# A change to a kernel

A Trainium2 kernel in raw Bass. Each change is traced through the code before it is run; then its result is given, and at the end why.

## The inputs

From the reference program:

~~~python
D_MODEL = 1024
BATCH = 1
SEQ = 512
DEPTH = 2
D_MIX = D_MODEL
N_DIRS = 2
DN_HEADS = 4
DN_DK = 128
DN_DV = 128
DN_KEY = DN_HEADS * DN_DK
DN_VAL = DN_HEADS * DN_DV
DN_CONV = 5
DN_CHUNK = 64
HY_WIDTH = D_MIX - DN_VAL
HY_ORDER = 2
HY_SHORT = 3
HY_EMB = 33
HY_FILTER_HIDDEN = 64
HY_DIRS = 2
HY_FAST_DECAY_PCT = 0.3
HY_SLOW_DECAY_PCT = 1.5
HY_DECAY_TARGET = 1e-2
D_FF = 2816
RMS_EPS = 1e-6
_O_Q = DN_KEY
_O_K = 2 * DN_KEY
_O_V = _O_K + DN_VAL
_O_Z = _O_V + DN_VAL
_O_B = _O_Z + N_DIRS * DN_HEADS
_O_A = _O_B + N_DIRS * DN_HEADS
D_IN = _O_A + 3 * HY_WIDTH
IN_SPLITS = (_O_Q, _O_K, _O_V, _O_Z, _O_B, _O_A)
N_MIXERS = 2
N_ATTN_LAYERS = (DEPTH + 1) // 2
N_POOL_LAYERS = DEPTH // 2
GRID_W = 64
EPS = 1e-6
HEAD_DIM = 64
N_HEADS = D_MODEL // HEAD_DIM
N_KV_HEADS = 4
GQA_GROUP = N_HEADS // N_KV_HEADS
Q_BLOCK = 128
ROPE_THETA = 10000.0
ROPE_PAIRS = HEAD_DIM // 4
QKV_DIM = (N_HEADS + 2 * N_KV_HEADS) * HEAD_DIM
POOL_WINDOWS = (2, 4, 8, 16)
MEM_LEN = 256
def setup_inputs(seed=0):
    out = dict(first_inputs(seed))
    for name, value in second_inputs(seed + 1).items():
        if name != "x":
            out[name + "_2"] = value
    return out
def setup_inputs(seed=0):
    import zlib
    import numpy as np
    out = dict(_drawn_inputs(seed))
    spreads = {}
    factors = {'ffn1_norm': 2.858,
     'dn_norm': 4.247,
     'hy_f_freq': 7.313,
     'hy_norm': 2.939,
     'ffn2_norm': 4.752,
     'attn_norm_2': 5.619,
     'attn_q_gain_2': 8.0,
     'attn_k_gain_2': 8.0,
     'xattn_norm_2': 7.494,
     'mem_norm_2': 5.213,
     'ffn_conv_b_2': 8.218,
     'pool_norm_2': 2.741,
     'pool_scale_2': 2.694,
     'ffn_norm_2': 3.156}
    for name, (base, spread) in spreads.items():
        noise = np.random.default_rng([zlib.crc32(name.encode()), seed]).standard_normal(out[name].shape)
        drawn = base * np.exp(spread * noise) if base else spread * noise
        out[name] = __import__('jax').numpy.asarray(drawn.astype(out[name].dtype))
    for name, factor in factors.items():
        out[name] = (out[name] * factor).astype(out[name].dtype)
    return out
~~~

## The kernel

This version passes the check below. Parts that the changes do not touch are left out, as marked.

~~~python
import math
from contextlib import ExitStack, contextmanager
import numpy as np
import concourse.bass as bass
from concourse import mybir
F32 = mybir.dt.float32
F32R = mybir.dt.float32r
ACT = mybir.ActivationFunctionType
ALU = mybir.AluOpType
AXIS = mybir.AxisListType
P = 128
T = 512
D = 1024
DEPTH = 2
KD = D // P
# ... lines 16 to 18 left out
HEADS = 4
DIRS = 2
DN_CONV = 5
HY = 512
HYT = HY // P
ORDERS = 2
# ... lines 25 to 28 left out
A_HEADS, A_KV, A_DIM = 16, 4, 64
# ... lines 30 to 32 left out
POOL_WINDOWS = (2, 4, 8, 16)
# ... lines 34 to 43 left out
C2_CONV = 40
N_COLS2 = C2_CONV + NF * 2 * 4
# ... lines 46 to 61 stand in the diff
            self.made[what] = self.sems.enter_context(self.nc.semaphore(f"{self.name}_{what}"))
# ... lines 63 to 88 stand in the diff
    def sem(self, what):
        return self.stage.sem(self.prefix + what)
class Steps:
    def __init__(self, eng, sem):
        self.eng, self.sem, self.count, self.base = eng, sem, 0, 0
    def then_wait(self, ins):
        ins.then_inc(self.sem, 1)
        self.count += 1
        self.eng.wait_ge(self.sem, self.base + self.count)
    @contextmanager
    def loop(self, i, turns, per_turn):
        before, self.base, self.count = self.base + self.count, self.base + self.count + i * per_turn, 0
# ... lines 101 to 109 left out
def product3(nc, out, w_hi, w_lo, x_hi, x_lo, start, stop, on=False):
    nc.tensor.matmul(out, w_hi, x_hi, start=start, stop=False, skip_group_check=on)
# ... lines 112 to 119 stand in the diff
    def __init__(self, nc, ctx, m, name, src, first, slots=(0, 1), kind=None, ahead=AHEAD):
        self.nc, self.m, self.src, self.first, self.slots, self.kind = nc, m, src, first, slots, kind
        self.ahead = ahead
        self.loaded = [ctx.enter_context(nc.semaphore(f"{name}_early{slot}")) for slot in range(2)]
        self.more = [ctx.enter_context(nc.semaphore(f"{name}_more{slot}")) for slot in range(2)] \
            if kind == "heads" else None
    def load(self, sp, S, turns=None):
        for slot in self.slots:
# ... lines 128 to 130 left out
    def load_more(self, sp, S):
        for slot in range(2):
            sp.wait_ge(S.sem("next_split"), slot + 1)
            sp.dma_start(self.m.w_raw[:, slot, :], self.src[self.first + 2 + slot]).then_inc(self.more[slot], 16)
    def split_act(self, act, S, used=None, slot=0):
# ... lines 136 to 140 left out
    def split_dve(self, dve, S, slot=0):
        dve.wait_ge(S.sem("next_hi"), slot + 1)
        self.nc.vector.tensor_tensor(self.m.w_lo[:, slot, :], self.m.w_raw[:, slot, :],
                                     self.m.w_hi[:, slot, :].bitcast(F32), ALU.subtract)\
            .then_inc(S.sem("next_split"), 1)
    def second_act(self, act, S, used=None):
        if self.kind in ("pairs", "rows"):
            self.split_act(act, S, used, 1)
    def second_dve(self, dve, S):
        if self.kind in ("pairs", "rows"):
            self.split_dve(dve, S, 1)
    def products(self, pe, S, mean=None):
# ... lines 153 to 193 stand in the diff
        for slot in range(2):
            S.made[f"w_early{slot}"] = early.loaded[slot]
            if early.more is not None:
                S.made[f"w_loaded{slot}"] = early.more[slot]
    def loads(self, sp, S, src, first, turns, base, width=UNIT):
# ... lines 199 to 203 left out
    def begin_act(self, act, nc, S):
        act.sem_inc(S.sem("w_hi0"), 1)
        if self.early.kind is not None:
            act.sem_inc(S.sem("w_hi1"), 1)
            return
        act.wait_ge(self.early.loaded[1], 16)
        nc.scalar.activation(self.hi[:, 1, :], self.raw[:, 1, :], ACT.Copy).then_inc(S.sem("w_hi1"), 1)
    def begin_dve(self, dve, nc, S):
        dve.sem_inc(S.sem("w_split0"), 1)
        if self.early.kind is not None:
            dve.sem_inc(S.sem("w_split1"), 1)
        else:
            self.split_dve(dve, nc, S, 1, 0)
    def split_act(self, act, nc, S, slot, turn, width=UNIT):
# ... lines 218 to 220 left out
    def split_dve(self, dve, nc, S, slot, turn, width=UNIT):
# ... lines 222 to 229 left out
    last = nc.vector.tensor_tensor(m.ssq[:, :], m.ssq[:, :], m.sq[:, :], ALU.add)
# ... lines 231 to 234 left out
def mean_square(nc, m):
    return nc.tensor.matmul(m.bank[7][:, :], m.mean[:, :], m.ssq[:, :], start=True, stop=True)
def root_act(act, nc, m, S):
    nc.scalar.activation(m.root[:, :], m.bank[7][:, :], ACT.Sqrt, bias=m.eps[:, 0:1]).then_inc(S.sem("rms"), 1)
def inverse_dve(dve, nc, m, S, steps, clear=True):
    dve.wait_ge(S.sem("rms"), 1)
    refine_rsqrt(nc, steps, m.rb[:, :], m.root[:, :], m.bank[7][:, :], m.sq[:, :])
    if clear:
        steps.then_wait(nc.vector.memset(m.ssq[:, :], 0.0))
# ... lines 244 to 249 left out
def hidden_act(act, nc, m, S, d, gain):
    act.wait_ge(S.sem("x_new"), d + 1)
    nc.scalar.activation(m.h_hi[:, d, :], m.x[:, d, :], ACT.Copy, scale=gain(d)).then_inc(S.sem("next_h_hi"), 1)
def hidden_dve(dve, nc, m, S, d, gain):
    dve.wait_ge(S.sem("next_h_hi"), d + 1)
    nc.vector.scalar_tensor_tensor(m.h_lo[:, d, :], m.x[:, d, :], gain(d), m.h_hi[:, d, :].bitcast(F32),
                                   op0=ALU.mult, op1=ALU.subtract).then_inc(S.sem("next_h"), 1)
def residual_dve(dve, nc, m, S, steps, d, psum, scale, gain, free=None):
# ... lines 258 to 260 left out
    if free is not None:
        dve.sem_inc(free, 1)
# ... lines 263 to 268 left out
def pair_pe(pe, nc, m, S, ring, i, base, x_tiles, first=None, free="pair_free", after=None, bank=0, slots=(0, 1)):
    for slot in slots:
        if first is None:
            pe.wait_ge(S.sem(f"w_split{slot}"), i + base + 1)
            pe.wait_ge(S.sem(f"{free}{slot}"), i + base + 1)
        begun = first == "out" or (first == "heads" and slot == 0)
        left = range(KD // 2) if first == "out" else range(HEADS_AHEAD, KD) if begun else range(KD)
        for j, k in [(j, k) for k in range(ring.early.ahead, KD) for j in range(2)] if first == "pairs" and slot == 0 else \
                [(j, k) for j in range(2) for k in left]:
            w_hi, w_lo = ring.tile(slot, j * KD + k)
            last = product3(nc, m.bank[bank + 2 * slot + j][:, :], w_hi, w_lo, *x_tiles(k),
                            start=(k == 0 and not begun), stop=(k == left[-1]))
            if k == left[-1]:
# ... lines 282 to 284 left out
def free_banks(dve, S, free="pair_free"):
    for slot in range(2):
# ... lines 287 to 293 stand in the diff
            if early.more is None:
# ... lines 295 to 297 left out
        def _(pe):
            if renorm is not None:
                mean_square(nc, m).then_inc(S.sem("mean_square"), 1)
# ... lines 301 to 305 left out
        def _(act):
            ring.begin_act(act, nc, S)
            if renorm is not None:
                act.wait_ge(S.sem("mean_square"), 1)
# ... lines 310 to 345 left out
def gated_ffn(nc, m, early, name, w_pair, pair_first, w_down, down_first, scale, own_gain, gain, then, inner=None):
# ... lines 347 to 349 left out
    begun = PLAIN // 2
# ... lines 351 to 357 stand in the diff
        a_hi = S.sb("act_hi", [P, NF, T], F32R)
# ... lines 359 to 396 left out
        def _(pe):
# ... lines 398 to 400 left out
            def summed(n):
# ... lines 402 to 408 left out
            def seven(s, k):
# ... lines 410 to 416 left out
                product(c, *part(t1), summed(0)).then_inc(done, 1)
                pe.wait_ge(S.sem(f"w_split{s}"), k + begun + 1)
                pe.wait_ge(copied, 4 * k + 1)
                product(a, t24_hi[s][:, 0, :], t24_lo[s][:, 0, :], summed(1), start=False).then_inc(done, 1)
# ... lines 421 to 434 left out
            def down(d, b, i, split=False):
                pe.wait_ge(S.sem(f"down_free{b}"), i + 1)
                for slot in range(2):
                    pe.wait_ge(S.sem(f"w_split{slot}"), d + turns + 1)
                    for k in range(half):
# ... lines 440 to 442 left out
                        w_hi, w_lo = ring.tile(slot, k)
# ... lines 444 to 557 left out
        def _(dve):
# ... lines 559 to 723 left out
            steps.then_wait(nc.vector.memset(m.ssq[:, :], 0.0))
# ... lines 725 to 748 left out
def conv_ffn(nc, m, early, name, w_pair, pair_first, w_down, down_first, scale, own_gain, gain, then, conv_column, band_src):
# ... lines 750 to 752 left out
    begun = CONV_PLAIN // 2
# ... lines 754 to 760 stand in the diff
        a_hi = S.sb("act_hi", [P, NF, T], F32R)
# ... lines 762 to 765 left out
        conv_s = m.normed
# ... lines 767 to 804 left out
        def _(pe):
# ... lines 806 to 808 left out
            def summed(n):
# ... lines 810 to 842 left out
            def down(d, b, i, split=False):
                pe.wait_ge(S.sem(f"down_free{b}"), i + 1)
                for slot in range(2):
                    pe.wait_ge(S.sem(f"w_split{slot}"), d + turns + 1)
                    for k in range(half):
# ... lines 848 to 850 left out
                        w_hi, w_lo = ring.tile(slot, k)
# ... lines 852 to 994 left out
        def _(dve):
# ... lines 996 to 1008 left out
            def taps(slot, i, j):
# ... lines 1010 to 1188 left out
def o_region(nc, ctx, m, name):
    m.o_at = (nc.sbuf_base + 31) // 32 * 32
    assert m.o_at % GRID == 0, m.o_at
    m.o_hi = ctx.enter_context(nc.sbuf_tensor(f"{name}_o_hi", [P, KD, T], F32R))
    m.o_lo = ctx.enter_context(nc.sbuf_tensor(f"{name}_o_lo", [P, KD, T], F32R))
class Places:
    def __init__(self, nc, m, name):
        self.nc, self.name, self.at, self.end = nc, name, m.o_at, m.o_at + 2 * KD * T * 4
# ... lines 1197 to 1204 left out
def token_squares_pe(nc, m, ssq, at):
    for t in range(TT):
        last = nc.tensor.matmul(m.bank[7][:, at + t:at + t + 1], ssq[:, t * P:(t + 1) * P], m.inv_d[:, 0:1],
                                start=True, stop=True)
    return last
# ... lines 1210 to 1214 left out
def rows_pe(pe, nc, m, S, ring, turn, banks, x_tile, tiles, waits=None, ahead=0):
    for slot in range(2):
        pe.wait_ge(S.sem(f"w_split{slot}"), turn + 1)
        for t, k4 in [(t, k4) for k4 in range(4) for t in range(tiles)] if slot == 0 else \
# ... lines 1219 to 1226 left out
            w_lo = ring.lo[:, slot, k4 * T:(k4 + 1) * T]
# ... lines 1228 to 1230 left out
            if k4 == 3:
                last.then_inc(S.sem(f"rows{slot}"), 1)
def attention(nc, m, io, early, gain, out_early, then):
# ... lines 1234 to 1245 left out
    def moved_then(i):
        j = PAIRS - 1 if i == A_HEADS + 2 else (i - 5) // 2
# ... lines 1248 to 1254 stand in the diff
            k_s = S.sb("k_s", [P, A_KV, T], F32R)
# ... lines 1256 to 1305 left out
            def _(pe):
                def rows(c, t, slot, first=0, end=4):
                    bank = row_bank(c, t)
                    for k4 in range(first, end):
                        k = 4 * slot + k4
                        tokens, w = slice(t * P, (t + 1) * P), slice(k4 * T, (k4 + 1) * T)
                        last = product3(nc, bank[:, :], m.h_hi[:, k, tokens], m.h_lo[:, k, tokens], ring.hi[:, slot, w],
                                        ring.lo[:, slot, w], start=(k == 0), stop=(k == KD - 1))
                    if end == 4:
                        last.then_inc(S.sem(f"rows{slot}"), 1)
# ... lines 1316 to 1369 left out
                        pe.wait_ge(S.sem("summed"), u - 1)
# ... lines 1371 to 1394 left out
                        pe.wait_ge(S.sem("o_lo"), pair - 1)
# ... lines 1396 to 1422 left out
            def _(act):
                def row_square(n):
# ... lines 1425 to 1430 left out
                    if c == 0:
                        values = row_bank(c, t)[:, 256:512].rearrange("p (k d) -> p k d", k=A_KV)
# ... lines 1433 to 1490 left out
                def summed(h, t):
# ... lines 1492 to 1494 left out
                    nc.scalar.activation(bank[:, :], bank[:, :], ACT.Exp, bias=least[:, u:u + 1], scale=-1.0, accum_out=total[:, u:u + 1]).then_inc(S.sem("summed"), 1)
                def made(h, st):
# ... lines 1497 to 1530 left out
                        act.wait_ge(S.sem("summed"), TT * i + TT)
# ... lines 1532 to 1584 left out
            def _(dve):
# ... lines 1586 to 1682 left out
                for i in range(LAST):
# ... lines 1684 to 1698 left out
                    if (j := moved_then(i)) is not None:
                        dve.wait_ge(S.sem("weighed"), 2 * TT * (j + 1))
                        nc.vector.tensor_copy(m.o_hi[:, j, :], m.bank[6 + j % 2][:, :]).then_inc(S.sem("o_hi"), 1)
                        dve.wait_ge(S.sem("o_hi"), j + 1)
                        nc.vector.tensor_tensor(m.o_lo[:, j, :], m.bank[6 + j % 2][:, :], m.o_hi[:, j, :].bitcast(F32),
                                                ALU.subtract).then_inc(S.sem("o_lo"), 1)
# ... lines 1705 to 1716 left out
def cross_attention(nc, m, io, i, early, gain, out_early, then):
    scale = float(X_DIM) ** -0.5
    mem_gain = column2(m, i, C2_MEM)
    H_T = lambda k: (m.h_hi[:, k, :], m.h_lo[:, k, :])
    with ExitStack() as ctx:
        def sb(name, shape, dtype=F32):
            return ctx.enter_context(nc.sbuf_tensor(f"x{i}_{name}", shape, dtype))
        o_region(nc, ctx, m, f"x{i}")
        q_at = (nc.sbuf_base + 31) // 32 * 32
        q_t = sb("q_t", [P, KD, T])
# ... lines 1727 to 1733 stand in the diff
            mem_hi = place("mem_hi", [P, KD, MEM], F32R)
            lo_at = place.at
# ... lines 1736 to 1762 left out
            def _(pe):
# ... lines 1764 to 1770 stand in the diff
                                        start=(k == 0), stop=(k == KD - 1))
                        if k == KD - 1:
                            last.then_inc(S.sem(f"tiles{slot}"), 1)
                tiles(0, 0, T, H_T, first=True)
                tiles(0, 1, T, H_T)
                if i == 0:
                    pe.wait_ge(S.sem("mem_squares"), 1)
                    token_squares_pe(nc, m, mssq, 0).then_inc(mnorm.sem("mean_square"), 1)
# ... lines 1779 to 1816 left out
                def values(h):
                    pe.wait_ge(S.sem("turned_lo"), 2 * h + 2)
                    for c in range(2):
                        if h == 1:
                            pe.wait_ge(S.sem("o_lo"), c + 1)
                        elif h == 2:
                            pe.wait_ge(S.sem("exp_done"), TT * (h + 1))
                        elif h == 3:
                            pe.wait_ge(S.sem("o_lo"), 2 + c + 1)
                        for st in range(MT):
                            d = slice(h * X_DIM + c * P, h * X_DIM + (c + 1) * P)
                            last = product3(nc, value_bank(h, c)[:, :], v_hi[:, st, d], v_lo[:, st, d],
                                            prob_t[:, h % 2, st, :], prob_t_lo[:, h, st, :],
                                            start=(st == 0), stop=(st == MT - 1))
                        last.then_inc(S.sem("o_done"), 1)
# ... lines 1832 to 1846 left out
                values(1)
                values(2)
                turn_weights(3)
                for j in range(2):
# ... lines 1851 to 1859 stand in the diff
                    for j in range(2):
                        act.wait_ge(S.sem(f"tiles{slot}"), 2 * (turn - 2) + j + 1)
# ... lines 1862 to 1879 left out
                def outputs(h):
                    for c in range(2):
                        act.wait_ge(S.sem("o_done"), 2 * h + c + 1)
                        nc.scalar.activation(m.o_hi[:, 2 * h + c, :], value_bank(h, c)[:, :], ACT.Copy)\
                            .then_inc(S.sem("o_hi"), 1)
                def split_next(turn, slot):
                    act.wait_ge(S.sem(f"tiles{slot}"), 2 * turn + 2)
# ... lines 1887 to 1894 left out
                if i == 0:
                    act.wait_ge(mnorm.sem("mean_square"), 1)
                    token_root_act(act, nc, m, mnorm)
                split_next(1, 0)
                for k in range(KD):
                    act.wait_ge(mnorm.sem("normed"), k + 1)
                    nc.scalar.activation(mem_hi[:, k, :], m.normed[:, k % 2, 0:MEM], ACT.Copy)\
                        .then_inc(mnorm.sem("h_hi"), 1)
                split_next(1, 1)
                for c in range(2):
                    for slot in range(2):
                        act.wait_ge(S.sem(f"rows{slot}"), MT * (c + 1))
# ... lines 1907 to 1916 left out
                out_early.split_act(act, S, (S.sem("tiles0"), 8))
                move_keys(5, 1)
                turned_out(0)
                out_early.split_act(act, S, (S.sem("tiles1"), 8), 1)
# ... lines 1921 to 1931 left out
            def _(dve):
# ... lines 1933 to 1960 left out
                    dve.wait_ge(mnorm.sem("h_hi"), k + 1)
# ... lines 1962 to 1968 left out
                        .then_inc(mnorm.sem("normed"), 1)
# ... lines 1970 to 2005 left out
                def rests(h):
                    for c in range(2):
                        dve.wait_ge(S.sem("o_hi"), 2 * h + c + 1)
                        nc.vector.tensor_tensor(m.o_lo[:, 2 * h + c, :], value_bank(h, c)[:, :],
                                                m.o_hi[:, 2 * h + c, :].bitcast(F32), ALU.subtract)\
                            .then_inc(S.sem("o_lo"), 1)
# ... lines 2012 to 2044 left out
def pool_map_pe(nc, m, g):
    for t in range(TT):
        out = mapped_tile(m, g, t)
        tokens = slice(t * P, (t + 1) * P)
        for c in range(2):
            w = slice((2 * g + c) * 2 * P, (2 * g + c + 1) * 2 * P)
            last = product3(nc, out, m.h_hi[:, 2 * g + c, tokens], m.h_lo[:, 2 * g + c, tokens],
                            m.w_hi[:, 0, w], m.w_lo[:, 0, w], start=(c == 0), stop=(c == 1))
# ... lines 2053 to 2059 stand in the diff
        rows = S.sb("rows", [P, len(POOL_WINDOWS), TT, 2 * P])
        groups = len(POOL_WINDOWS)
# ... lines 2062 to 2066 left out
        def _(pe):
# ... lines 2068 to 2071 left out
            def windowed(g):
                pe.wait_ge(S.sem("scaled"), TT * (g + 1))
                for j in range(2):
# ... lines 2075 to 2079 left out
                    for a, b, blocks in pool_segments():
                        for t in blocks:
                            at = a - (t * P - REACH)
                            last = nc.tensor.matmul(m.bank[WINDOWED[d % 3]][:, a:b], rows[:, g, t, j * P:(j + 1) * P],
                                                    band[:, g, t, at:at + b - a], start=(t == blocks[0]),
                                                    stop=(t == blocks[-1]))
                    last.then_inc(S.sem("windowed"), 1)
# ... lines 2087 to 2094 stand in the diff
            for g in range(groups):
# ... lines 2096 to 2102 left out
        def _(act):
            token_root_act(act, nc, m, S)
            act.wait_ge(S.sem("inverted"), 1)
            def scaled(g):
                act.wait_ge(S.sem("mapped"), g + 1)
                for t in range(TT):
                    nc.scalar.activation(rows[:, g, t, :], mapped_tile(m, g, t), ACT.Copy, scale=m.rinv[:, t:t + 1]).then_inc(S.sem("scaled"), 1)
            def finish(d):
                act.wait_ge(S.sem("mapped"), min(groups, d // 2 + 1))
                hidden_act(act, nc, m, S, d, gain)
                if d >= 2:
                    act.wait_ge(S.sem("summed"), d - 1)
                nc.scalar.activation(m.normed[:, d % 2, :], m.x[:, d, :], ACT.Square).then_inc(S.sem("squared"), 1)
# ... lines 2116 to 2126 left out
        def _(dve):
# ... lines 2128 to 2130 left out
            dve.sem_inc(S.sem("inverted"), 1)
            steps.then_wait(nc.vector.memset(m.ssq[:, :], 0.0))
# ... lines 2133 to 2141 left out
            then.second_dve(dve, S)
SINES = (16, 20, 24)
# ... lines 2144 to 2150 stand in the diff
        ba = place("ba", [P, KD * 16])
        ba_parts = place("ba_parts", [P, KD, 32], F32R)
# ... lines 2153 to 2158 left out
        values = gate_values(nc, m, S, gates, L)
# ... lines 2160 to 2181 left out
        def _(pe):
# ... lines 2183 to 2201 left out
            for k in range(KD):
                h_hi, h_lo = h_tile(k)
# ... lines 2204 to 2226 left out
            for n in range(4):
                pe.wait_ge(S.sem("folded_value"), n // 2 + 1)
                for c in range(HYT):
                    last = nc.tensor.transpose(m.bank[4 + n][:, c * P:(c + 1) * P],
# ... lines 2231 to 2237 stand in the diff
            ring.begin_act(act, nc, S)
# ... lines 2239 to 2400 left out
        for to, beta in ((gates.beta_r, gates.beta), (gates.beta_r2, gates.beta_r)):
# ... lines 2402 to 2471 left out
def delta_places(nc, m, L):
    def tile(ap):
        return ap.rearrange("p (h n) -> p h n", h=HEADS)
    made = {("state", 0): tile(m.normed[:, 0, :]), ("state", 1): tile(m.normed[:, 1, :]), ("y", 0): tile(m.sq[:, :]),
# ... lines 2476 to 2483 left out
    free = [m.w_raw_at + i * T * 4 for i in range(2 * UNIT // T)]
# ... lines 2485 to 2490 left out
def first_turn(nc, m, gates, made, qkv_t):
# ... lines 2492 to 2494 left out
        b.ahead, b.chunk = m.bank[6 + l], (0, TT - 1)[l]
# ... lines 2496 to 2523 left out
    def pe_keys(pe, S):
        for l, b in enumerate(lanes):
# ... lines 2526 to 2542 stand in the diff
            return S.sb(name, shape), at
        table = S.sb("dft", [P, DFT_COLS])
        spec, spec_at = placed("spec", [P, ORDERS, 2, TT, HY])
# ... lines 2546 to 2558 left out
        rows = over("rows", [P, ORDERS, TT, HY], m.hy_at, HYT * T * 4)
# ... lines 2560 to 2581 left out
        def _(pe):
# ... lines 2583 to 2593 left out
            def taps(n):
# ... lines 2595 to 2601 left out
                last.then_inc(S.sem("taps"), 1)
# ... lines 2603 to 2636 left out
            pe.sem_inc(S.sem("taps"), 1)
# ... lines 2638 to 2669 left out
                    pe.wait_ge(S.sem("spectrum_out"), 8)
                forward(1, f)
# ... lines 2672 to 2678 stand in the diff
                if i == 0:
                    act.wait_ge(S.sem("turned_back"), 1)
                act.wait_ge(S.sem("rows_turned"), max(4, i + 1))
                nc.scalar.activation(rows[:, n // TT - 1, n % TT, :], turned_bank(i)[:, :], ACT.Copy)\
# ... lines 2683 to 2704 left out
        def _(dve):
            steps = Steps(dve, S.sem("dve_steps"))
            def combine(n):
                o, t = n // TT, n % TT
                dve.wait_ge(S.sem("taps"), n + 1)
# ... lines 2710 to 2779 left out
            turn0.dve_steps(dve, S)
            gated(1, 0)
            turn0.dve_gaps(dve, S)
# ... lines 2783 to 2789 stand in the diff
        junk = nc.alloc_sbuf_tensor_at(f"delta{L}_junk", [P, T], F32, offset=m.o_at + HYT * T * 4)
# ... lines 2791 to 2815 left out
        def sem(what, l):
            return S.sem(f"{what}{l}")
        def piece_bank(b, which, n):
            return b.ahead if n or which is None else b.bank[which]
        def kept(what, l, n):
            if n < TT // 2:
                return sem(what + "_kept", l), n + KEPT[0].count(what + "_kept"), made[what + "_kept", n, l][:, :, :]
# ... lines 2823 to 2835 left out
        mean, rms, rinv, rtmp = (t[:, 0:2 * HEADS].rearrange("p (c h) -> p c h", h=HEADS)
# ... lines 2837 to 2856 left out
        def _(pe):
# ... lines 2858 to 2929 left out
                last.then_inc(S.sem("mean_square"), 1)
# ... lines 2931 to 2948 left out
            for n in range(TT):
# ... lines 2950 to 3027 left out
                for l, b in enumerate(lanes):
# ... lines 3029 to 3035 left out
                    for h in range(HEADS):
# ... lines 3037 to 3039 left out
                        last = nc.tensor.matmul(o, b.v_new[:, h, :], b.attn[n % 2][:, h, :], start=(n == 0), stop=True)
# ... lines 3041 to 3044 left out
                        last.then_inc(sem("o_done", l), 1)
# ... lines 3046 to 3055 stand in the diff
                if made_by(what, n):
                    act.wait_ge(sem(what, l), made_by(what, n))
# ... lines 3058 to 3094 left out
            def keep(what, n, done, bank):
                for l, b in enumerate(lanes if n < TT // 2 else ()):
                    if done is not None:
                        act.wait_ge(sem(done, l), made_by(done, n))
                    move(made[what, n, l], bank(b)).then_inc(sem(what, l), 1)
# ... lines 3100 to 3134 left out
                nc.scalar.activation(m.o_hi[:, 0:HEADS, t], z_t[:, :, t], ACT.Copy).then_inc(sem("o_hi", l), 1)
# ... lines 3136 to 3211 left out
                        .then_inc(sem("attn", l), 1)
# ... lines 3213 to 3282 left out
                dve.wait_ge(S.sem("mean_square"), n - TT + 3)
# ... lines 3284 to 3304 left out
                dve.wait_ge(sem("o_hi", l), n - TT + 3)
# ... lines 3306 to 3371 left out
def persistent(nc, ctx):
    m = Group()
    def sb(name, shape, dtype=F32):
        return ctx.enter_context(nc.sbuf_tensor(name, shape, dtype))
# ... lines 3376 to 3388 left out
    m.normed = sb("normed", [P, 2, T])
    m.ssq = sb("ssq", [P, T])
# ... lines 3391 to 3396 left out
    m.mean = sb("mean", [P, P])
# ... lines 3398 to 3410 left out
    m.w_lo = top("w_lo", [P, 2, UNIT], F32R)
    m.w_lo_at = at
    m.w_hi = top("w_hi", [P, 2, UNIT], F32R)
    m.h_lo = top("hidden_lo", [P, KD, T], F32R)
    m.h_hi = top("hidden_hi", [P, KD, T], F32R)
    m.arena_end = at
    m.added, m.added_count = ctx.enter_context(nc.semaphore("conv_added")), 0
    m.band_loaded = ctx.enter_context(nc.semaphore("band_loaded"))
    m.bank = [ctx.enter_context(nc.psum_tensor(f"bank{b}", [P, T], F32)) for b in range(8)]
# ... lines 3420 to 3424 left out
    return lambda k: m.cols[:, at + k:at + k + 1]
# ... lines 3426 to 3432 stand in the diff
            v = ap.rearrange("p (j k) -> p j k", j=2)
            return [v[:, :, h * T:(h + 1) * T] for h in range(2)]
        raw, hi, lo = (halves(w[:, 0, :]) for w in (m.w_raw, m.w_hi, m.w_lo))
# ... lines 3436 to 3460 left out
        def _(pool):
            steps = Steps(pool, S.sem("pool_steps"))
            nc.gpsimd.memset(m.eps[:, :], EPS).then_inc(S.sem("eps_made"), 1)
            nc.gpsimd.memset(m.mean[:, :], 1.0 / D).then_inc(S.sem("mean_made"), 1)
# ... lines 3465 to 3476 left out
        def _(act):
            act.wait_ge(S.sem("eps_made"), 1)
            nc.scalar.activation(m.rtmp[:, 0:1], m.eps[:, :], ACT.Sqrt)
            def tile(k):
                if k % 2 == 0:
                    act.wait_ge(S.sem(f"x_loaded{k // 2}"), 16)
                nc.scalar.activation(m.h_hi[:, k, :], m.x[:, k, :], ACT.Copy, scale=gain(k)).then_inc(S.sem("next_h_hi"), 1)
# ... lines 3484 to 3501 left out
        def _(dve):
            steps = Steps(dve, S.sem("dve_steps"))
            nc.vector.memset(m.ssq[:, :], 0.0).then_inc(S.sem("zeros"), 1)
# ... lines 3505 to 3510 left out
            weights_rest(0).then_inc(S.sem("next_split"), 1)
# ... lines 3512 to 3521 left out
            steps.then_wait(nc.vector.tensor_tensor(m.ssq[:, :], m.ssq[:, :], m.sq[:, :], ALU.add))
            dve.wait_ge(S.sem("four_added"), 1)
            nc.vector.tensor_tensor(m.ssq[:, :], m.ssq[:, :], pairs[:, 2, :], ALU.add).then_inc(S.sem("squares"), 1)
            then.second_dve(dve, S)
            dve.wait_ge(S.sem("consts"), 48)
            first = DEPTH * N_COLS + C2_MIX
# ... lines 3528 to 3534 stand in the diff
            for k in [*range(own - 2), own, own - 2, own - 1, *range(own + 1, KD)]:
# ... lines 3536 to 3569 left out
def mixer(nc, m, io, L, early, gain, out_early, then):
    with ExitStack() as ctx:
        def sb(name, shape):
            return ctx.enter_context(nc.sbuf_tensor(f"mix{L}_" + name, shape, F32))
# ... lines 3574 to 3577 left out
        gates.sum, gates.last, gates.to_end = sb("sum", [P, TT, 8]), sb("last", [P, TT, 8]), sb("to_end", [P, TT, 8])
# ... lines 3579 to 3581 left out
        gates.mean, gates.hy = sb("mean", [P, 2 * HEADS]), sb("hy", [P, 4, TT])
# ... lines 3583 to 3585 left out
        with ExitStack() as inner:
# ... lines 3587 to 3590 left out
            made = delta_places(nc, m, L)
            taps = (nc.alloc_sbuf_tensor_at(f"mix{L}_taps_w", [P, 2, ORDERS * HY], F32, offset=m.w_raw_at),
                    nc.alloc_sbuf_tensor_at(f"mix{L}_fade", [P, TT, HY], F32, offset=m.w_raw_at + UNIT * 4))
            mixer_in(nc, m, early, io, L, qkv_t, z_t, hy_t, fold, m.sq, gates, taps)
            hy_rows = hyena(nc, m, io, L, hy_t, fold, m.sq, taps, first_turn(nc, m, gates, made, qkv_t))
        delta_rule(nc, m, L, z_t, qkv_t, hy_rows, gates, made, out_early)
        out_stage(nc, m, out_early, f"mixout{L}", io["w_out"], L * (KD // 2), gain, then)
DFT_COLS = 6 * TT * T // 2
# ... lines 3599 to 3604 stand in the diff
        begin(nc, m, io, column(m, 0, C_FFN1), ffn1)
        for L in range(DEPTH):
            mix_in, mix_out = early(f"mixin{L}", "w_in", L * 14, kind="pairs"), early(f"mixout{L}", "w_out", L * (KD // 2), kind="out")
            ffn2 = early(f"ffn2_{L}", "w_gu2", L * NF, kind="pairs")
            gated_ffn(nc, m, ffn1, f"ffn1_{L}", io["w_gu1"], L * NF, io["w_down1"], L * 2 * KD, 0.5,
                      column(m, L, C_FFN1), column(m, L, C_MIX), mix_in)
            mixer(nc, m, io, L, mix_in, column(m, L, C_FFN2), mix_out, ffn2)
            if L + 1 < DEPTH:
                ffn1 = early(f"ffn1_{L + 1}", "w_gu1", (L + 1) * NF, kind="pairs")
                gated_ffn(nc, m, ffn2, f"ffn2_{L}", io["w_gu2"], L * NF, io["w_down2"], L * 2 * KD, 0.5,
                          column(m, L, C_FFN2), column(m, L + 1, C_FFN1), ffn1)
            else:
                qkv = early("qkv", "w_qkv", 0, kind="rows")
                gated_ffn(nc, m, ffn2, f"ffn2_{L}", io["w_gu2"], L * NF, io["w_down2"], L * 2 * KD, 0.5,
                          column(m, L, C_FFN2), twice_gain(m), qkv, inner=lambda d: m.final[:, d:d + 1])
        def conv_column(i):
            base = DEPTH * N_COLS + i * N_COLS2 + C2_CONV
            return lambda f, j: lambda tap: m.cols[:, bass.ds(base + (f * 2 + j) * 4 + tap, 1)]
        mix = qkv
        for i in range(DEPTH):
            proj = early(f"xproj{i}", "w_xattn", 12 * i, kind="pairs")
            if i % 2 == 0:
                attention(nc, m, io, mix, column2(m, i, C2_X), early("attn_out", "w_attn_o", 0, kind="split"), proj)
            else:
                pool_mixer(nc, m, io, i, mix, column2(m, i, C2_X), proj)
            ffnc = early(f"ffnc{i}", "w_gu3", i * NF, kind="pairs")
            cross_attention(nc, m, io, i, proj, column2(m, i, C2_FFN), early(f"xout{i}", "w_xattn_o", 4 * i, kind="heads"), ffnc)
            more = i + 1 < DEPTH
            mix = early("pool", "w_pool", 0, slots=(0,), kind="pool") if more else None
            conv_ffn(nc, m, ffnc, f"ffnc{i}", io["w_gu3"], i * NF, io["w_down3"], i * 2 * KD, 1.0,
                     column2(m, i, C2_FFN), column2(m, i + 1, C2_MIX) if more else None, mix, conv_column(i), io["c_band"])
        final_norm(nc, m, "norm2", 1, out)
# ... lines 3637 to 3656 left out
def _constants():
# ... lines 3658 to 3694 left out
    for g, w in enumerate(POOL_WINDOWS):
        lo, hi = np.clip(n - w // 2, 0, T), np.clip(n + w - w // 2, 0, T)
        whole = ((n[:, None] >= lo) & (n[:, None] < hi)) / (hi - lo) - np.eye(T)
# ... lines 3698 to 3760 left out
~~~

## The check

Each version is built for the chip and then run in the instruction-level simulator with its race detector on. The run must end, and the outputs must be finite and agree with the reference within bounds. A version can fail by a data race, a semaphore race, a deadlock, NaN or inf, wrong values, a read of memory that it has not written, or a refusal by the build. The simulator fills memory that was never written with NaN and refuses most reads of bytes that still belong to an earlier tile.

## Change 1, to the kernel above

~~~diff
--- before.py
+++ after.py
@@ -46,16 +46,20 @@
 class Group:
     pass
 GRID = 512
+class Run:
+    def __init__(self, nc, block, left):
+        self.nc, self.block, self.left = nc, block, left
+        self.expected, self.ended = 0, []
 class Stage:
-    ended = []
-    def __init__(self, nc, name, settle=False):
-        self.nc, self.name, self.settle = nc, name, settle
+    def __init__(self, nc, name, run, settle=False):
+        self.nc, self.name, self.run, self.settle = nc, name, run, settle
         self.made = {}
         self.ctx, self.sems = ExitStack(), ExitStack()
-        self.block = nc.Block(no_gpsimd_drain=True)
+        self.block = self
+        self.arrived = self.pool = False
     def __enter__(self):
         self.ctx.__enter__()
-        self.block.__enter__()
+        self.before = self.run.expected
         return self
     def sem(self, what):
         if what not in self.made:
@@ -63,26 +67,74 @@
         return self.made[what]
     def sb(self, name, shape, dtype=F32):
         return self.ctx.enter_context(self.nc.sbuf_tensor(f"{self.name}_{name}", shape, dtype))
+    def enter(self, eng):
+        if self.before:
+            eng.wait_ge(self.run.left, self.before)
+    def leave(self, last):
+        last.then_inc(self.run.left, 1)
+        self.arrived = True
+    def clear(self, sp, numbers):
+        first = 0
+        for i in range(1, len(numbers) + 1):
+            if i == len(numbers) or numbers[i] != numbers[i - 1] + 1:
+                sp.sem_clear(range(numbers[first], numbers[i - 1] + 1))
+                first = i
+    def sync(self, program):
+        self.run.expected += 1
+        def whole(sp):
+            self.enter(sp)
+            for sems, numbers in self.run.ended:
+                self.clear(sp, numbers)
+            program(sp)
+            sp.sem_inc(self.run.left, 1)
+        self.run.block.sync(whole)
+    def tensor(self, program):
+        self.run.expected += 1
+        def whole(pe):
+            self.enter(pe)
+            program(pe)
+            if not self.arrived:
+                pe.drain()
+                pe.sem_inc(self.run.left, 1)
+        self.run.block.tensor(whole)
+    def whole(self, program):
+        self.run.expected += 1
+        def whole(eng):
+            self.enter(eng)
+            program(eng)
+            eng.drain()
+            eng.sem_inc(self.run.left, 1)
+        return whole
+    def scalar(self, program):
+        self.run.block.scalar(self.whole(program))
+    def vector(self, program):
+        self.run.block.vector(self.whole(program))
+    def gpsimd(self, program):
+        self.pool = True
+        self.run.expected += 1
+        def whole(pool):
+            self.enter(pool)
+            program(pool)
+            pool.sem_inc(self.run.left, 1)
+        self.run.block.gpsimd(whole)
     def __exit__(self, *exc):
-        self.block.__exit__(*exc)
-        if exc[0] is None:
-            numbers = sorted(s.num for s in self.made.values())
-            first = 0
-            for i in range(1, len(numbers) + 1):
-                if i == len(numbers) or numbers[i] != numbers[i - 1] + 1:
-                    self.nc.sync.sem_clear(range(numbers[first], numbers[i - 1] + 1))
-                    first = i
-        Stage.free()
-        Stage.ended.append(self.sems)
-        if self.settle:
-            self.nc.all_engine_barrier()
-            Stage.free()
+        run = self.run
+        if not self.pool:
+            run.block.gpsimd(self.enter)
+        for sems, numbers in run.ended:
+            sems.close()
+        numbers = sorted(s.num for s in self.made.values())
+        run.ended = [] if self.settle else [(self.sems, numbers)]
+        if self.settle and exc[0] is None:
+            all_left = run.expected
+            run.expected += 1
+            def tail(sp):
+                sp.wait_ge(run.left, all_left)
+                self.clear(sp, numbers)
+                sp.sem_inc(run.left, 1)
+            run.block.sync(tail)
+            self.sems.close()
         self.ctx.__exit__(*exc)
-    @staticmethod
-    def free():
-        for sems in Stage.ended:
-            sems.close()
-        Stage.ended.clear()
 class Renamed:
     def __init__(self, stage, prefix):
         self.stage, self.prefix = stage, prefix
@@ -112,8 +164,9 @@
     nc.tensor.matmul(out, w_hi, x_lo, start=False, stop=False, skip_group_check=on)
     return nc.tensor.matmul(out, w_lo, x_hi, start=False, stop=stop, skip_group_check=on)
 UNIT = 2 * KD * P
-AHEAD = 4
-AHEAD_ROWS = 2
+AHEAD = 6
+BEHIND = 2
+AHEAD_ROWS = 3
 OUT_BANK = 2
 HEADS_AHEAD = 6
 class Early:
@@ -153,41 +206,54 @@
         nc, m = self.nc, self.m
         pe.wait_ge(S.sem("next_split"), 1)
         if self.kind == "pairs":
-            for k in range(self.ahead):
+            def tiles(first, end):
+                for k in range(first, end):
+                    for j in range(2):
+                        c = slice((j * KD + k) * P, (j * KD + k + 1) * P)
+                        last = product3(nc, m.bank[j][:, :], m.w_hi[:, 0, c], m.w_lo[:, 0, c], m.h_hi[:, k, :],
+                                        m.h_lo[:, k, :], start=(k == 0), stop=False)
+                return last
+            for k in range(self.ahead - BEHIND):
                 pe.wait_ge(S.sem("next_h"), k + 1)
-                for j in range(2):
-                    c = slice((j * KD + k) * P, (j * KD + k + 1) * P)
-                    product3(nc, m.bank[j][:, :], m.w_hi[:, 0, c], m.w_lo[:, 0, c], m.h_hi[:, k, :], m.h_lo[:, k, :],
-                             start=(k == 0), stop=False)
+                last = tiles(k, k + 1)
+            pe.wait_ge(S.sem("next_h"), self.ahead)
             if mean is None:
                 pe.wait_ge(S.sem("squares"), 1)
-                mean_square(nc, m)
+                last = mean_square(nc, m)
             else:
-                mean()
+                last = mean() or last
+            S.leave(last)
+            tiles(self.ahead - BEHIND, self.ahead)
         elif self.kind == "rows":
-            for k in range(AHEAD_ROWS):
-                pe.wait_ge(S.sem("next_h"), k + 1)
+            def rows(k):
                 for t in range(TT):
                     tokens, c = slice(t * P, (t + 1) * P), slice(k * T, (k + 1) * T)
                     product3(nc, m.bank[t][:, :], m.h_hi[:, k, tokens], m.h_lo[:, k, tokens], m.w_hi[:, 0, c],
                              m.w_lo[:, 0, c], start=(k == 0), stop=False)
+            for k in range(AHEAD_ROWS - 1):
+                pe.wait_ge(S.sem("next_h"), k + 1)
+                rows(k)
+            pe.wait_ge(S.sem("next_h"), AHEAD_ROWS)
             pe.wait_ge(S.sem("squares"), 1)
             pe.wait_ge(S.sem("inner_summed"), KD)
             token_squares_pe(nc, m, m.normed[:, 1, :], TT)
-            token_squares_pe(nc, m, m.ssq, 0)
+            S.leave(token_squares_pe(nc, m, m.ssq, 0))
+            rows(AHEAD_ROWS - 1)
         elif self.kind == "pool":
             for g in range(2):
                 pe.wait_ge(S.sem("next_h"), 2 * g + 2)
                 pool_map_pe(nc, m, g)
             pe.wait_ge(S.sem("squares"), 1)
-            token_squares_pe(nc, m, m.ssq, 0)
-    def out_products(self, pe, S, slot, j, tiles=range(KD // 2, KD), start=True):
+            S.leave(token_squares_pe(nc, m, m.ssq, 0))
+    def out_products(self, pe, S, slot, j, tiles=range(KD // 2, KD), start=True, split=False):
         nc, m = self.nc, self.m
-        pe.wait_ge(S.sem("next_split"), slot + 1)
+        if not split:
+            pe.wait_ge(S.sem("next_split"), slot + 1)
         for k in tiles:
             c = slice((j * KD + k) * P, (j * KD + k + 1) * P)
-            product3(nc, m.bank[OUT_BANK + 2 * slot + j][:, :], m.w_hi[:, slot, c], m.w_lo[:, slot, c],
-                     m.o_hi[:, k, :], m.o_lo[:, k, :], start=(start and k == tiles[0]), stop=False)
+            last = product3(nc, m.bank[OUT_BANK + 2 * slot + j][:, :], m.w_hi[:, slot, c], m.w_lo[:, slot, c],
+                            m.o_hi[:, k, :], m.o_lo[:, k, :], start=(start and k == tiles[0]), stop=False)
+        return last
 class Ring:
     def __init__(self, S, m, early):
         self.raw, self.hi, self.lo, self.early = m.w_raw, m.w_hi, m.w_lo, early
@@ -287,7 +353,7 @@
         dve.sem_inc(S.sem(f"{free}{slot}"), 1)
 def out_stage(nc, m, early, name, w, first, gain, then, renorm=None):
     turns = KD // 4
-    with Stage(nc, name) as S:
+    with Stage(nc, name, m.run) as S:
         ring = Ring(S, m, early)
         @S.block.sync
         def _(sp):
@@ -351,7 +417,7 @@
     th, kh, quarter = T // 2, KD // 2, KD // 2 * P
     first, later = slice(0, th), slice(th, T)
     P1, M5, U2, U3 = range(4)
-    with Stage(nc, name) as S:
+    with Stage(nc, name, m.run) as S:
         ring = Ring(S, m, early)
         at = (nc.sbuf_base + 31) // 32 * 32
         assert at % GRID == 0
@@ -754,7 +820,7 @@
     th, kh, quarter = T // 2, KD // 2, KD // 2 * P
     first, later = slice(0, th), slice(th, T)
     P1, M5, U2, U3 = range(4)
-    with Stage(nc, name) as S:
+    with Stage(nc, name, m.run) as S:
         ring = Ring(S, m, early)
         at = (nc.sbuf_base + 31) // 32 * 32
         assert at % GRID == 0
@@ -1248,7 +1314,7 @@
         return j if i >= 5 and (i % 2 == 1 or i == A_HEADS + 2) else None
     with ExitStack() as ctx:
         o_region(nc, ctx, m, "a")
-        with Stage(nc, "attn") as S:
+        with Stage(nc, "attn", m.run) as S:
             ring = Ring(S, m, early)
             rot = nc.alloc_sbuf_tensor_at("attn_rot", [P, 2, A_HEADS // 2, TT, 2, A_DIM], F32R, offset=m.o_at)
             q_s = S.sb("q_s", [P, 4, T], F32R)
@@ -1727,7 +1793,7 @@
         prob_t_lo = nc.alloc_sbuf_tensor_at(f"x{i}_prob_t_lo", [P, X_HEADS, MT, T], F32R, offset=q_at)
         k_t = sb("k_t", [P, KD, MEM])
         v_hi, v_lo = sb("v_hi", [P, MT, D], F32R), sb("v_lo", [P, MT, D], F32R)
-        with Stage(nc, f"xproj{i}") as S:
+        with Stage(nc, f"xproj{i}", m.run) as S:
             ring = Ring(S, m, early)
             place = Places(nc, m, f"xproj{i}")
             mem = place("mem", [P, KD, MEM])
@@ -1764,7 +1830,7 @@
                 def tiles(turn, slot, n, x_tiles, first=False):
                     if turn:
                         pe.wait_ge(S.sem(f"w_split{slot}"), turn + 1)
-                    for j, k in [(j, k) for k in range(AHEAD, KD) for j in range(2)] if first else \
+                    for j, k in [(j, k) for k in range(early.ahead, KD) for j in range(2)] if first else \
                             [(j, k) for j in range(2) for k in range(KD)]:
                         w_hi, w_lo = ring.tile(slot, j * KD + k)
                         last = product3(nc, tile_bank(turn, slot, j)[:, 0:n], w_hi, w_lo, *x_tiles(k),
@@ -1851,9 +1917,9 @@
                     pe.wait_ge(S.sem("o_lo"), 4)
                     out_early.out_products(pe, S, 0, j, range(KD // 2))
                 values(3)
-                for j in range(2):
-                    pe.wait_ge(S.sem("o_lo"), 6)
-                    out_early.out_products(pe, S, 0, j, range(KD // 2, HEADS_AHEAD), start=False)
+                pe.wait_ge(S.sem("o_lo"), 6)
+                S.leave(out_early.out_products(pe, S, 0, 0, range(KD // 2, HEADS_AHEAD), start=False))
+                out_early.out_products(pe, S, 0, 1, range(KD // 2, HEADS_AHEAD), start=False, split=True)
             @S.block.scalar
             def _(act):
                 def move_keys(turn, slot):
@@ -2053,7 +2119,7 @@
     return last
 def pool_mixer(nc, m, io, i, early, gain, then):
     scale_column = column2(m, i, C2_SCALE)
-    with Stage(nc, "pool") as S:
+    with Stage(nc, "pool", m.run) as S:
         for slot in range(2):
             S.made[f"w_early{slot}"] = early.loaded[slot]
         band = m.band
@@ -2087,8 +2153,11 @@
             def mean_squares(tiles):
                 for d in tiles:
                     pe.wait_ge(S.sem("squared"), d + 1)
-                    nc.tensor.matmul(m.bank[7][:, :], m.mean[:, :], m.normed[:, d % 2, :], start=(d == 0),
-                                     stop=(d == KD - 1)).then_inc(S.sem("summed"), 1)
+                    last = nc.tensor.matmul(m.bank[7][:, :], m.mean[:, :], m.normed[:, d % 2, :], start=(d == 0),
+                                            stop=(d == KD - 1))
+                    if d < KD - 1:
+                        last.then_inc(S.sem("summed"), 1)
+                return last
             pe.sem_inc(S.sem("mapped"), 2)
             mapped(2)
             pe.wait_ge(m.band_loaded, 16)
@@ -2144,7 +2213,7 @@
 def mixer_in(nc, m, early, io, L, qkv_t, z_t, hy_t, fold, hid, gates, taps):
     first = L * 14
     col = lambda at: m.cols[:, L * N_COLS + at:L * N_COLS + at + 1]
-    with Stage(nc, f"mixin{L}") as S:
+    with Stage(nc, f"mixin{L}", m.run) as S:
         ring = Ring(S, m, early)
         place = Places(nc, m, f"mixin{L}")
         mid = place("mid", [P, 4, T])
@@ -2231,7 +2300,7 @@
                                                folded[:, n // 2, c, n % 2 * P:(n % 2 + 1) * P], m.ident[:, :])
                 last.then_inc(S.sem("value_turned"), 1)
             pe.wait_ge(S.sem("w_ready"), 1)
-            first_tap(nc, m, hid, taps[0])
+            S.leave(first_tap(nc, m, hid, taps[0]))
         @S.block.scalar
         def _(act):
             values.act = act
@@ -2526,17 +2595,19 @@
             pe.wait_ge(S.sem("gaps"), l + 1)
             for h in range(HEADS):
                 k = qkv_t[:, HEADS + h, b.chunk * P:(b.chunk + 1) * P]
-                nc.tensor.matmul(b.ahead[:, h * P:(h + 1) * P], k, k, start=True, stop=True)
+                last = nc.tensor.matmul(b.ahead[:, h * P:(h + 1) * P], k, k, start=True, stop=True)
+        return last
     v.dve_steps, v.dve_gaps, v.pe_spread, v.pe_keys, v.act_grown = dve_steps, dve_gaps, pe_spread, pe_keys, act_grown
     return v
 def tap_bank(m, n, i):
     return m.bank[i if n == 0 else 6 - 2 * (n % 2) + i]
 def first_tap(nc, m, hid, w):
     for i in range(2):
-        nc.tensor.matmul(tap_bank(m, 0, i)[:, :], hid[:, 0:P], w[:, i, 0:HY], start=True, stop=True)
+        last = nc.tensor.matmul(tap_bank(m, 0, i)[:, :], hid[:, 0:P], w[:, i, 0:HY], start=True, stop=True)
+    return last
 TURNED = (4, 5, 8, 9, 6, 7, 10, 11)
 def hyena(nc, m, io, L, hy_t, fold, hid, taps_from, turn0):
-    with Stage(nc, f"hyena{L}", settle=True) as S:
+    with Stage(nc, f"hyena{L}", m.run, settle=True) as S:
         half = T // 2
         def placed(name, shape):
             at = (nc.sbuf_base + 31) // 32 * 32
@@ -2672,7 +2743,7 @@
             backward(1, 0)
             turn0.pe_spread(pe, S)
             backward(1, 1)
-            turn0.pe_keys(pe, S)
+            S.leave(turn0.pe_keys(pe, S))
         @S.block.scalar
         def _(act):
             for i, n in enumerate(TURNED):
@@ -2783,7 +2854,7 @@
             gated(1, 1)
     return z
 def delta_rule(nc, m, L, z_t, qkv_t, hy_rows, gates, made, then):
-    with Stage(nc, f"delta{L}", settle=True) as S:
+    with Stage(nc, f"delta{L}", m.run, settle=True) as S:
         def over(name, at):
             return nc.alloc_sbuf_tensor_at(f"delta{L}_" + name, [P, HEADS, T], F32, offset=m.o_at + at)
         sqs, both = over("sqs", 0), over("both", KD * T * 4)
@@ -3046,10 +3117,10 @@
             then.out_products(pe, S, 0, 0)
             mean_squares(LAST)
             then.out_products(pe, S, 0, 1)
-            then.out_products(pe, S, 1, 0)
+            S.leave(then.out_products(pe, S, 1, 0))
             for l in range(DIRS):
                 inverse_spread(LAST, l)
-            then.out_products(pe, S, 1, 1)
+            then.out_products(pe, S, 1, 1, split=True)
         @S.block.scalar
         def _(act):
             def wait(what, l, n):
@@ -3426,7 +3497,7 @@
 def twice_gain(m):
     return lambda k: m.twice[:, k:k + 1]
 def begin(nc, m, io, gain, then):
-    with Stage(nc, "begin") as S:
+    with Stage(nc, "begin", m.run) as S:
         squares = S.sb("squares", [P, KD, T])
         pairs = S.sb("square_pairs", [P, KD // 2, T])
         def halves(ap):
@@ -3528,7 +3599,7 @@
             nc.vector.tensor_tensor(m.twice[:, :], m.final[:, 0:KD], m.cols[:, first:first + KD], ALU.mult)
 BESIDE = 2
 def final_norm(nc, m, name, which, out):
-    with Stage(nc, name, settle=True) as S:
+    with Stage(nc, name, m.run, settle=True) as S:
         @S.block.sync
         def _(sp):
             own = KD - BESIDE
@@ -3599,6 +3670,8 @@
 def program(nc, io, out):
     with ExitStack() as ctx:
         m = persistent(nc, ctx)
+        left = ctx.enter_context(nc.semaphore("left"))
+        m.run = Run(nc, ctx.enter_context(nc.Block(no_gpsimd_drain=True)), left)
         def early(name, w, first, slots=(0, 1), kind=None, ahead=AHEAD):
             return Early(nc, ctx, m, name, io[w], first, slots, kind, ahead)
         ffn1 = early("ffn1_0", "w_gu1", 0, kind="pairs", ahead=KD - 1)
~~~

### Trace

1. Hunks in order.
 - `Run`/`Stage`: one block for the whole program. Each engine waits `left >= before` on entry and adds 1 on leaving; SP clears the previous stage's semaphores in the next stage; a settled stage gets an SP `tail`.
 - `AHEAD` 4→6, `BEHIND` 2, `AHEAD_ROWS` 2→3.
 - `Early.products`: the last tiles of "pairs" (banks 0, 1) and "rows" (banks 0 to 3) go after `S.leave`. `out_products` gains `split` and a return value.
 - Stage constructors take `m.run`.
 - Cross attention: `AHEAD` becomes `early.ahead`; leave sits between two out products (banks 2, 3).
 - Pool: no `summed` increment at d = 7.
 - `mixer_in`, `hyena`: leave on the last matmul. `delta_rule`: leave before `inverse_spread` and the last out product (bank 5).
 - `program`: makes `left` and the block.

2. Can `left >= before` be met by a wrong mix of increments? With SP, PE, ACT, DVE and Pool in `begin`, `expected` goes 0→5. The next stage has `before` = 5 and, without Pool, four programs, so the stage after waits for 9. An engine adds its second-stage 1 only after its own `enter` has seen 5, so the value 5 means all five left. The same holds at 9 and at the settled tails, where `all_left` is taken before `run.expected += 1`. A stage without Pool registers only `self.enter`, which waits and adds nothing, and `expected` is not raised. The counts agree.

3. Does an arrival mean completed work? ACT and DVE issue `drain()` and then `sem_inc`. The Trainium skill's PSUM page says an increment on a trailing sequencer instruction is no completion signal and a drain is, so these two are sound. PE either drains, or puts the increment on a matmul. The TensorE page says matmuls start and complete in order, so a matmul's increment covers all earlier ones. Pool adds without a drain: its printed memsets carry `eps_made` and `mean_made` increments. ACT waits on `eps_made`; the `mean_made` wait is not printed, and neither are the other Pool lines.

4. Could a clear meet a live wait? Stage n's numbers are cleared by SP in stage n+1 after `left >= before`. They are closed only when stage n+1 exits, so the earliest reuse is stage n+2, whose engines wait for SP's `sem_inc` that follows the clear. A settled stage clears in `tail`, and the next `before` includes the tail's own 1. The remaining danger is a PE wait issued after the leave. For "pairs", `tiles(4, 6)` has no wait, because `pe.wait_ge(S.sem("next_h"), self.ahead)` stands before it. `rows(2)` has none either. The cross-attention call with `split=True` drops the `next_split` wait, and the j = 0 call on the same slot has already made it.

5. Delta: after the leave come `inverse_spread(LAST, 0)`, `inverse_spread(LAST, 1)` and `out_products(pe, S, 1, 1, split=True)`. The body of `inverse_spread` is left out. If its results feed the last chunk's DVE or ACT work, those engines cannot drain and leave before it is done, and `tail` waits for them; the printed lines do not show that consumer. The out product needs `next_split >= 2`, which the (1, 0) call already waited for. It reads `o_hi`/`o_lo` tiles 4 to 7 and `w_hi`/`w_lo` slot 1, and writes bank 5. All are persistent or in the mixer's outer context.

6. What do the trailing pair products touch while the next stage runs? At ahead = 6: k = 0..3 before the leave, 4 and 5 after. They read `m.w_hi[:, 0, c]`, `m.w_lo` and `m.h_hi`/`m.h_lo` tiles 4 and 5, and write banks 0 and 1. The weights and hidden tiles are made in `persistent`. The next stage's early readers use bank 7: `root_act`, and `refine_rsqrt` in `inverse_dve`, then `memset(m.ssq)`. The matmul that reads `m.ssq` carries the leave itself, so the memset is ordered. Different banks give no collision. Slot 0 of `w_hi` is offered by `begin_act` as already split; a new split into it should follow a product in PE's own later stream, though `split_act` is left out. For `begin`, ahead = 7 gives tiles 0..4 and then 5, 6.

7. Rows: k = 0, 1 before, k = 2 after, into banks 0 to 3. The token squares use bank 7, and the leave is on the `m.ssq` pass, after the `m.normed` pass, so both reads are complete. The attention consumer of `AHEAD_ROWS` is left out. One tile, k4 = 3, remains in slot 0, so a `rows` call with `first=3` still has a matmul to carry the `rows0` increment.

8. Do the consumers resume at 6? `pair_pe` uses `range(ring.early.ahead, KD)`, and cross attention now uses `early.ahead`, giving k = 6, 7 with `start=(k == 0)` false: 6 + 2 = 8 tiles. Conv, gated and mixer-in consumers are left out. `begin`'s ahead = 7 was already accepted by `gated_ffn`.

9. Pool, the cyclic suspicion: PE now waits `next_h >= 6` before `mean()`, formerly 4. `finish(d)` runs in order: `hidden_act(d)`, then for d >= 2 `act.wait_ge(S.sem("summed"), d - 1)`. The sixth `next_h` needs `hidden_act(5)`, hence `finish(4)` complete, hence `summed >= 3`, so d = 0, 1, 2 of `mean_squares` must be issued before `then.products`. At ahead 4 only `summed >= 1` was needed. `mean_squares(tiles)` takes a range, and the windowed loop may interleave early ranges, but the calls are left out. With d = 0..3 in the loop there is no cycle; with only d = 0, 1 there it hangs. Printed lines settle neither.

10. Pool's dropped increment: ACT's largest printed wait on `summed` is d − 1 = 6 at d = 7, and increments at d = 0..6 give 7. So 6 is met. The d = 7 matmul carries `left` instead, if `mean` returns it; `mean() or last` otherwise takes an earlier tile matmul. The lambda's return is not printed.

11. `first_tap` and `pe_keys` now return their last matmul. Nothing follows on PE in those programs. The next stage's immediate `pe.sem_inc(S.sem("taps"), 1)` comes after `enter`, so banks 0 and 1 are complete when DVE reads them.

12. Weighing: no printed line yields a certain fault. The foremost open risk is the pool hang of step 9, next the hidden delta lines. The riskiest new access is PE writing banks 0 and 1 and reading hidden tiles 4 and 5 while the next stage runs. Its reads are ordered after the writes of tiles 4 and 5 by `pe.wait_ge(S.sem("next_h"), self.ahead)` ahead of `S.leave(last)`; the next stage's accesses rest on that stage's own waits. The forecast is that the version should pass.

Verdict before the run: it passes the check (chance of passing: 66 in 100).

### Result

The version passed the check.

## Why change 1 passed

A near version failed with a semaphore race:

~~~text
SemaphoreRace: SP (I-5698) clears semaphore 196:delta0_next_split from 2 to 0 and is not ordered after PE (I-4880)'s wait for it >= 2, which this update can make false again: on hardware the wait may pass before that, after it, or never.
~~~

From that version to this one:

~~~diff
--- before.py
+++ after.py
@@ -57,5 +57,5 @@
         self.ctx, self.sems = ExitStack(), ExitStack()
         self.block = self
-        self.arrived = False
+        self.arrived = self.pool = False
     def __enter__(self):
         self.ctx.__enter__()
@@ -111,4 +111,5 @@
         self.run.block.vector(self.whole(program))
     def gpsimd(self, program):
+        self.pool = True
         self.run.expected += 1
         def whole(pool):
@@ -119,4 +120,6 @@
     def __exit__(self, *exc):
         run = self.run
+        if not self.pool:
+            run.block.gpsimd(self.enter)
         for sems, numbers in run.ended:
             sems.close()
@@ -243,7 +246,8 @@
             pe.wait_ge(S.sem("squares"), 1)
             S.leave(token_squares_pe(nc, m, m.ssq, 0))
-    def out_products(self, pe, S, slot, j, tiles=range(KD // 2, KD), start=True):
+    def out_products(self, pe, S, slot, j, tiles=range(KD // 2, KD), start=True, split=False):
         nc, m = self.nc, self.m
-        pe.wait_ge(S.sem("next_split"), slot + 1)
+        if not split:
+            pe.wait_ge(S.sem("next_split"), slot + 1)
         for k in tiles:
             c = slice((j * KD + k) * P, (j * KD + k + 1) * P)
@@ -1916,5 +1920,5 @@
                 pe.wait_ge(S.sem("o_lo"), 6)
                 S.leave(out_early.out_products(pe, S, 0, 0, range(KD // 2, HEADS_AHEAD), start=False))
-                out_early.out_products(pe, S, 0, 1, range(KD // 2, HEADS_AHEAD), start=False)
+                out_early.out_products(pe, S, 0, 1, range(KD // 2, HEADS_AHEAD), start=False, split=True)
             @S.block.scalar
             def _(act):
@@ -3117,5 +3121,5 @@
             for l in range(DIRS):
                 inverse_spread(LAST, l)
-            then.out_products(pe, S, 1, 1)
+            then.out_products(pe, S, 1, 1, split=True)
         @S.block.scalar
         def _(act):
~~~

The weakest place is a PE wait issued after PE has already counted itself out. In `delta_rule`, `S.leave(then.out_products(pe, S, 1, 0))` puts the `left` increment on that call's last matmul. `inverse_spread` and `then.out_products(pe, S, 1, 1, split=True)` follow it. The stage has `settle=True`, so SP's `tail` waits for `left >= all_left` and then clears the stage's semaphores. It can do so while PE still has instructions to issue.

With `split=True`, `if not split:` skips `pe.wait_ge(S.sem("next_split"), slot + 1)`. Nothing is lost: the (1, 0) call, earlier on the same engine, already waited for `next_split` >= 2.

The near version lacked that argument, so its (1, 1) call waited for 2 again after the leave. The message names exactly this: SP (I-5698) clears `delta0_next_split` from 2 to 0, unordered with PE (I-4880)'s wait for >= 2. That I-4880 belongs to the (1, 1) call is likely, since the message gives no source line. The cross-attention call with `split=True` removes the same pattern, with a wait for 1; the near version had that wait too, but the message shown does not name it.

The rule comes from the code and the message: an arrival covers only the waits before it.

On a chip. No chip run of this version is shown, and a pass in the simulator leaves that open.

The trace in hindsight. Steps 4 and 5 decided it: step 4 names "a PE wait issued after the leave" as the danger, and step 5 finds that the (1, 0) call already waited for `next_split` 2. Recounted, slot 1 gives 1 + 1 = 2, and bank 2 + 2 + 1 = 5.



Step 5 left `inverse_spread` open, step 9 the `mean_squares` calls and step 10 the value that `mean` returns; all three rest on left-out lines. Steps 3, 6, 7 and 8 also leave unprinted parts: Pool's remaining lines, `split_act` and some consumers. The pass settles the pool hang of step 9 for this version, and shows that the checker found no unordered wait in `inverse_spread`. It does not show which unprinted line orders them.

To carry over. When a stage barrier becomes an arrival count that an engine raises before its last instructions, list every semaphore wait that the engine still issues after the arrival. For each that remains, find what orders it before the clear; one that repeats an earlier wait of that engine can be dropped.
